# A change to a kernel

A Trainium2 kernel in raw Bass. Each change is traced through the code before it is run; then its result is given, and at the end why.

## The inputs

From the reference program:

~~~python
D_MODEL = 1024
BATCH = 1
SEQ = 256
DEPTH = 1
CHUNK = 64
HEAD_DIM = 64
N_HEADS_A = 8
N_HEADS_B = 8
D_A = N_HEADS_A * HEAD_DIM
D_B = N_HEADS_B * HEAD_DIM
D_MIX = D_A + D_B
N_LEFT_CHUNKS = 8
BAND_CHUNKS = N_LEFT_CHUNKS + 1
REL_CLIP = 128
Q_BLOCK = 128
D_FF = 2816
CONV_WIDTH = 3
LN_EPS = 1e-5
DEEPNORM_ALPHA = (2.0 * DEPTH) ** 0.25
DEEPNORM_BETA = (8.0 * DEPTH) ** -0.25
PROJ_COLS = 3 * D_A + N_HEADS_A + 3 * D_B
SPLITS = (D_A, 2 * D_A, 3 * D_A, 3 * D_A + N_HEADS_A,
          3 * D_A + N_HEADS_A + D_B, 3 * D_A + N_HEADS_A + 2 * D_B)
DEPTH_2 = 2
RET_HEADS = 4
RET_DK = 256
RET_DV = 512
RET_CHUNK = 128
MLA_HEADS = 8
MLA_NOPE = 128
MLA_ROPE = 64
MLA_V = 128
MLA_Q_RANK = 256
MLA_KV_RANK = 256
ATTN_Q_BLOCK = 128
MOBA_HEADS = 16
MOBA_DH = D_MODEL // MOBA_HEADS
MOBA_BLOCK = 256
MOBA_TOPK = 3
MOBA_Q_CHUNK = 32
ROPE_THETA = 10000.0
RMS_EPS = 1e-6
NEG = -1e30
DN_ALPHA = (2.0 * DEPTH_2) ** 0.25
DN_BETA = (8.0 * DEPTH_2) ** -0.25
N_ODD = DEPTH_2 // 2
def setup_inputs(seed=0):
    out = dict(first_inputs(seed))
    for name, value in second_inputs(seed + 1).items():
        if name != "x":
            out[name + "_2"] = value
    return out
def setup_inputs(seed=0):
    import zlib
    import numpy as np
    out = dict(_drawn_inputs(seed))
    spreads = {}
    factors = {'rel_bias': 3.554,
     'conv_b': 6.068,
     'ln2_b': 2.72,
     'q_norm_even_2': 8.0,
     'w_uq_even_2': 2.99,
     'kv_norm_even_2': 8.0}
    for name, (base, spread) in spreads.items():
        noise = np.random.default_rng([zlib.crc32(name.encode()), seed]).standard_normal(out[name].shape)
        drawn = base * np.exp(spread * noise) if base else spread * noise
        out[name] = __import__('jax').numpy.asarray(drawn.astype(out[name].dtype))
    for name, factor in factors.items():
        out[name] = (out[name] * factor).astype(out[name].dtype)
    return out
~~~

## The kernel

This version passes the check below. Parts that the changes do not touch are left out, as marked.

~~~python
from contextlib import ExitStack
import numpy as np
import concourse.bass as bass
from concourse import mybir
ALU = mybir.AluOpType
ACT = mybir.ActivationFunctionType
AX_X = mybir.AxisListType.X
F32 = mybir.dt.float32
F32R = mybir.dt.float32r
I32 = mybir.dt.int32
P = 128
S = 256
# ... lines 13 to 16 left out
FT = DFF // P
PIECE = 1024
RING = 6
RAW = 5
# ... lines 21 to 27 stand in the diff
ALPHA1 = 2.0 ** 0.25
ALPHA2 = 4.0 ** 0.25
HD = 64
SCALE_64 = HD ** -0.5
# ... lines 32 to 37 left out
C2 = float(np.float32(0.0019350051879882812))
# ... lines 39 to 41 left out
def bank_of(first, x):
    return first + x if first >= 4 else (first + x) % 4
def chunks():
    out = []
    def add(name, kind, n_units, src, tiles, who, evac, pick, **kw):
        out.append(dict(name=name, kind=kind, n=n_units, src=src, tiles=tiles, who=who, evac=evac, pick=pick, **kw))
# ... lines 48 to 53 left out
    add("f", "F", 1, "X", k8, "dve", ("forget",), ("w_in", None, cols(FA, 8)), m=8, beside=32)
    feat("kA", KA, 0, 0)
    feat("qA", QA, 0, 0)
    add("vA", "A", 4, "X", k8, "act", ("copy_tok", 0), ("w_in", None, cols(VA, 512)))
# ... lines 58 to 62 left out
    for unit in (2, 3):
        for name, c0 in (("k", KB), ("q", QB)):
            add(f"{name}B1{unit - 2}", "F", 1, "X", k8, "act", ("copy_feat", name, 1, unit, 1),
# ... lines 66 to 175 left out
JOBS = []
for h in range(8):
    JOBS.append(dict(kind="fox", s=0, h=h, qk=["f", f"kA{h // 4}", f"qA{h // 4}"], v="vA", g=None, tile=h // 2))
for h in range(8):
    u = "0" if h < 4 else f"1{h // 2 - 2}"
    JOBS.append(dict(kind="band", s=1, h=h, qk=[f"kB{u}", f"qB{u}"], v="vB", g=None, tile=4 + h // 2))
for h in range(8):
    JOBS.append(dict(kind="mla", s=0, h=h % 4, qk=["kpe", f"mlaq{h // 4}", f"mlakv{h // 4}"], v=f"mlakv{h // 4}",
                     g=f"mg{h // 4}{h // 2 % 2}", tile=h))
for h in range(16):
    JOBS.append(dict(kind="moba", s=1 - h // 8, h=h % 8, qk=[f"mk{h // 8}{h // 4 % 2}", f"mq{h // 8}{h // 4 % 2}"], v=f"mv{h // 8}",
                     g=f"mgt{h // 8}{h // 4 % 2}", tile=h // 2))
def four(j):
    return j < 12 or j >= 24
TJ = []
def new_t(src, dst, split, bank, needs, tiles=1):
    TJ.append(dict(src=src, dst=dst, split=split, bank=bank, needs=needs, tiles=tiles))
    return len(TJ) - 1
def plan():
    order, given, pending, turning = [], set(), [], []
    state = dict(hi=0, lo=0, credit=0)
    def emit(step, *gives):
        order.append(step)
        given.update(gives)
    def background():
        if pending and pending[0][0] <= given:
            _, steps, gives = pending.pop(0)
            for st in steps:
                emit(st)
            given.update(gives)
    def require(names):
        while not names <= given:
            if not pending[0][0] <= given:
                given.update(name for name, _ in turning)
                turning.clear()
            need, steps, gives = pending.pop(0)
            assert need <= given, (names - given, need - given)
            for st in steps:
                emit(st)
            given.update(gives)
    def split_to(u, parts=("hi", "lo")):
        for part in parts:
            while state[part] < min(u, NU):
                emit((f"split_{part}", state[part]))
                state[part] += 1
    def evacuate(c):
        emit(("evac", c))
        if CH[c]["evac"][0] in ("rope", "mla_q"):
            turning.append([CH[c]["name"], TURN_WAIT])
        else:
            given.add(CH[c]["name"])
    def run(name, rate, needs=lambda i: set(), early=0, between=(), tail=(), inside={}, first=0):
# ... lines 228 to 232 left out
        halves += [(i, part) for i in range(max(early, first), n - late) for part in (0, 1)]
        halves += [(i, 0) for i in range(n - late, n) if late] + [(i, 1, nn) for nn in (0, 1) for i in range(n - late, n) if late]
        split_to(ch["u0"] + early + first)
        for x, half in enumerate(halves):
            i, part = half[:2]
            u = ch["u0"] + i
# ... lines 239 to 244 stand in the diff
            if late and i == n - 1 and part == 0:
                emit(("norm_first", ch["evac"][1]))
            if late and half == (n - 1, 1, 0):
                for part_ in ("norm_mean", "norm_scale") if name != "out3" else ("norm_mean", "norm_rest"):
                    for q in range(2):
                        emit((part_, ch["evac"][1], 0, q))
                emit(("norm_half", ch["evac"][1]))
# ... lines 252 to 265 left out
            while turning and turning[0][1] <= 0:
                given.add(turning.pop(0)[0])
# ... lines 268 to 271 left out
            if x == len(halves) - 1 - (2 if late else 0):
                for st in tail:
                    emit(st)
            if x == len(halves) - 1:
                evacuate(c)
    def attention(jobs):
        firsts = list(jobs)[::2]
        of = "L1" if firsts[0] < 16 else "L2" if firsts[0] < 24 else "L3"
        def done(p):
            return {f"{of}y{JOBS[x]['tile']}" for x in (p, p + 1)}
        def gates(p):
            return {JOBS[x]["g"] for x in (p, p + 1)} - {None}
        def by_four(q, p):
# ... lines 285 to 287 left out
            at = 6 if of == "L1" else 7
            for i in range(4):
                units[at + i].append(("pt", q + i))
# ... lines 291 to 297 stand in the diff
                need[4] |= gates(p) | gates(p + 2)
                units[5].append(("ylo", p))
                gives[5] |= done(p) | done(p + 2)
            pending.extend(zip(need, units, gives))
        if of == "L3":
            for q in firsts[::2]:
                by_four(q, None if q == firsts[0] else q - 4)
            pending.append(({JOBS[q]["v"]}, [("pv", q)], set()))
            pending.append((gates(q) | gates(q + 2), [("yout", q)], set()))
            pending.append((set(), [("ylo", q)], done(q) | done(q + 2)))
            return
        if of == "L1":
            for q in (0, 4, 8):
                by_four(q, q - 4 if q else None)
            for e in (12, 14):
                s0, s1, s2, s3 = [("scores", e)], [("exp", e), ("soft", e + 1)], [("exp", e + 1), ("norm", e)], [("norm", e + 1)]
                need, gives = [set(JOBS[e]["qk"] + JOBS[e + 1]["qk"]), set(), set(), set()], [set() for _ in range(4)]
                if e == 12:
                    s0.append(("pv", 8))
                    need[0] |= {JOBS[8]["v"]}
# ... lines 318 to 324 left out
                pending.extend(zip(need, (s0, s1, s2, s3), gives))
            o, p = firsts[-2:]
            pending.append((gates(o), [("yout", o), ("ylo", o)], done(o)))
            pending.append((set(), [("pt", p), ("pt", p + 1)], set()))
            pending.append((set(), [], set()))
            pending.append(({JOBS[p]["v"]}, [("pv", p)], set()))
            pending.append((gates(p), [("yout", p)], set()))
            pending.append((set(), [("ylo", p)], done(p)))
            return
        e, o = firsts
        pending.append(({name for x in jobs for name in JOBS[x]["qk"]}, [("scores", e), ("soft", e)], set()))
        pending.append((set(), [("exp", e), ("soft", e + 1)], set()))
# ... lines 337 to 343 left out
        pending.append((set(), [("pv", o)], set()))
        pending.append((gates(o), [("yout", o)], set()))
        pending.append((set(), [("ylo", o)], done(o)))
    def retention(r):
        s = set([f"rk{r}", f"rq{r}"])
        pending.append((s, [("ret_s", r)], set()))
        pending.append((set(), [("ret_hi", r)], set()))
        pending.append((set(), [("ret_lo", r)], set()))
        pending.append((s | {f"rv{r}", f"rg{r}"}, [("ret_o", r)], set()))
        pending.extend((set(), [], set()) for _ in range(3))
        for i in (0, 2):
            t = new_t(("ry", r, i), ("S", 8 + 4 * r + i), True, 3 if i == 0 else 2, r, 2)
            pending.append((set(), [("turn", t)], {f"L2y{8 + 4 * r + i}", f"L2y{9 + 4 * r + i}"}))
    def turn_x(base, t):
        return [("turn", new_t(("x", t, q), ("X", t, q), True, 2 * t + q, base)) for q in range(2)]
    def norm_second(l, u):
        split_to(u)
        emit(("norm_mean", l, 1, 0))
        emit(("norm_mean", l, 1, 1))
        emit(("norm_scale", l, 1, 0))
        emit(("norm_scale", l, 1, 1))
        return turn_x(l + 1, 1)
    emit(("load", "start"))
    tok0, tok1 = turn_x(0, 0), turn_x(0, 1)
    emit(("warm",))
    split_to(1)
    emit(tok0[0])
    emit(tok1[0])
    emit(("split_hi", 1, 0))
    emit(("split_lo", 1, 0))
    emit(tok0[1])
    emit(tok1[1])
    emit(("mm", 0, 0))
    split_to(2)
    emit(("mm", 1, 0))
    emit(("mm", 0, 1))
    split_to(5)
    evacuate(BY["f"])
# ... lines 382 to 392 stand in the diff
    run("up01", 0, early=4, between=rest)
    first = [("turn", new_t(("up", t), ("conv", t), False, t, t, 2)) for t in (0, 1)]
    first = [first[0], ("conv", 0), first[1], ("conv", 1), ("gelu", 0)]
    for j in range(2, FT + 2):
        if j < FT:
            run(f"up{j}", 0, tail=first if j == 2 else (),
                inside={(0, 1): [("taps", j - 1)], (1, 0): [("conv", j - 1)]} if j > 2 else {})
        if j == FT:
            emit(("taps", j - 1))
            emit(("conv", j - 1))
        if j <= FT:
            emit(("gelu", j - 1))
        emit(("h_split", j - 2))
        if 14 <= j < 22 and j % 2 == 0:
            emit(("angles", j // 2 - 7))
    emit(("load", "ln", 1))
    emit(("load", "even"))
    run("down", 0, tail=turn_x(2, 0), inside={(8, 0): [("sines",)]})
    rest = norm_second(1, CH[BY["rv0"]]["u0"] + 4)
    run("rv0", 0, early=4, between=rest)
    run("mqkv", 0, early=4, inside={(2, 1): [("latent_0",)]})
    run("kpe", 0)
    run("mg00", 0)
    run("mg01", 0, inside={(1, 0): [("turn", new_t(("mn", i), ("S", 20 + i), True, i // 2, 0, 2)) for i in (0, 2)]})
    for name in ("mlaq0", "mlakv0"):
        run(name, 0)
    attention(range(16, 20))
    for name in ("rk0", "rq0", "rk1", "rq1"):
        run(name, 1)
    require({"L2y3"})
    for name in ("mg10", "mg11"):
        run(name, 0)
    for name in ("mlaq1", "mlakv1"):
        run(name, 0)
    attention(range(20, 24))
    retention(0)
    run("rg0", 1)
# ... lines 430 to 436 left out
    for name in ("rv2", "rg2"):
        run(name, 1)
    retention(3)
    require({"L2y15"})
    run("rv3", 1)
    run("rg3", 1)
    run("out2", 1, lambda i: {f"L2y{i}"}, early=2, tail=turn_x(3, 0), inside={(4, 0): [("load", "ln", 2)]})
    rest = norm_second(2, CH[BY["mv0"]]["u0"] + 4)
    run("mv0", 0, early=4, between=rest)
    for name in ("mk00", "mq00", "mgt00"):
        run(name, 0)
    attention(range(24, 40))
    for name in ("mk01", "mq01", "mgt01", "mk10", "mq10", "mk11", "mq11", "mv1", "mgt10", "mgt11"):
        run(name, 1)
    emit(("load", "ln", 3))
    run("out3", 1, lambda i: {f"L3y{i}"}, early=2)
    for part_ in ("norm_mean", "norm_scale"):
        for q in range(2):
            emit((part_, 3, 1, q))
    emit(("store",))
# ... lines 457 to 463 left out
def score_banks(n):
    return [0, 1, 2, 3] if JOBS[n]["kind"] == "mla" else [0, 3]
def pt_bank(n):
    return (0, 3, 1, 2)[n % 4] if four(n) else 2 + n % 2 if JOBS[n]["kind"] == "mla" else 1 + n % 2
def out_bank(n):
    return 3 if JOBS[n]["kind"] == "mla" else 2
BANKS = dict(pt=lambda n: [pt_bank(n)], pv=lambda n: [out_bank(n)], turn=lambda n: [TJ[n]["bank"]],
             ret_s=lambda n: [0], ret_o=lambda n: [1, 2])
DOWN = CH[BY["down"]]["u0"]
def job_banks(step):
    if step[0] == "scores":
# ... lines 475 to 481 stand in the diff
    return [(b, x) for b in whole for x in (0, 1)]
BANK_BEFORE = {}
_last = {}
# ... lines 485 to 491 left out
for _s in ORDER:
# ... lines 493 to 501 left out
    elif _s[0] == "ylo":
        _last_of = _s[1] + (3 if four(_s[1]) else 1)
        for _j in range(_s[1], _last_of + 1):
            _seen[("S", JOBS[_j]["tile"])] = ("y", _last_of // 2)
    elif _s[0] == "mm":
        FILLED[_s] = dict(_seen)
MN_TURN = [_s[1] for _s in ORDER if _s[0] == "turn" and TJ[_s[1]]["src"][0] == "mn"]
RET_TURN = {r: max((n for n in RANK if TJ[n]["src"][:2] == ("ry", r)), key=RANK.get) for r in range(4)}
# ... lines 510 to 516 stand in the diff
def constants():
    c = np.zeros((P, NCONST), np.float32)
    def put(name, a):
        c[:, CONST[name][0]:CONST[name][1]] = a
    q, k = np.arange(P)[:, None], np.arange(P)[None, :]
    tri = np.where(k <= q, 0.0, NEG).astype(np.float32)
    put("ident", np.eye(P, dtype=np.float32))
    put("causal", np.concatenate([tri, np.zeros((P, P), np.float32), tri], 1))
    put("band", np.where(k // 64 <= q // 64, 0.0, NEG).astype(np.float32))
    p = np.arange(P)
    f64 = np.float32(10000.0) ** (np.arange(0, 64, 2, dtype=np.float32) / np.float32(64))
# ... lines 528 to 533 stand in the diff
    d = np.arange(S)[None, :] - np.arange(P)[:, None]
    t = np.where(d[None] >= 0, g[:, None, None] ** np.maximum(d, 0)[None], 0.0) / 16.0
    return np.ascontiguousarray(t.transpose(1, 0, 2)).astype(np.float32)
def build(nc, t):
    with ExitStack() as ctx:
        def sb(name, shape, dt=F32):
            return ctx.enter_context(nc.sbuf_tensor(name, shape, dt))
        def sem(name):
            return ctx.enter_context(nc.semaphore(name))
        raw = sb("raw", [P, RAW, PIECE])
# ... lines 544 to 560 left out
        ptb = sb("ptb", [P, 2, 3 * P])
        ph = sb("ph", [P, 2, 3 * P], F32R)
        small = sb("small", [P, 96])
        tab = sb("tab", [P, 2, 2, S])
# ... lines 565 to 571 stand in the diff
        qpeT, kpeT = peT[:, 0:2, :], peT[:, 2:3, :]
        ptb2 = decay[:, :, :].rearrange("p h s -> p (h s)")[:, 0:6 * P].rearrange("p (b n) -> p b n", b=2)
        spare = peT[:, :, :].rearrange("p a s -> p (a s)").rearrange("p (b n) -> p b n", b=2)
        X_hi, X_lo = X[:, :, 0, :], X[:, :, 1, :]
        fox = rtmp[0:8, :, :].rearrange("p t (a s) -> p (t a) s", a=2)
        bias = gate[:, :, :, :].rearrange("p s t n -> p (s t n)").rearrange("p (h k) -> p h k", h=8)
# ... lines 578 to 601 left out
        def const(name):
            a, b = CONST[name]
            return cst[:, a:b]
        ident = const("ident")
# ... lines 606 to 611 left out
        landed = [sem(f"landed{i}") for i in range(RAW)]
        hi_done, lo_done, w_used = sem("hi_done"), sem("lo_done"), sem("w_used")
        evac_act, evac_dve = sem("evac_act"), sem("evac_dve")
        t_ready, t_hi, t_lo = sem("t_ready"), sem("t_hi"), sem("t_lo")
        sc_ready, max_done, exp_done = sem("sc_ready"), sem("max_done"), sem("exp_done")
        pt_ready, pt_copied, o_ready, y_done = sem("pt_ready"), sem("pt_copied"), sem("o_ready"), sem("y_done")
        p_done, y_hi, y_lo = sem("p_done"), sem("y_hi"), sem("y_lo")
        gap_zero, low_copied = sem("gap_zero"), sem("low_copied")
# ... lines 620 to 626 stand in the diff
        ang_done, sin_done, tab_done = sem("ang_done"), sem("sin_done"), sem("tab_done")
        ln_ready, cum_ready = sem("ln_ready"), sem("cum_ready")
        tap_act, tap_dve, gelu_done, h_done, h_hi, h_lo = (sem("tap_act"), sem("tap_dve"), sem("gelu_done"),
                                                           sem("h_done"), sem("h_hi"), sem("h_lo"))
        conv_done, half_copied = sem("conv_done"), sem("half_copied")
        pow_done, x_ready = sem("pow_done"), sem("x_ready")
        pow_in = sem("pow_in")
        mn_ready = sem("mn_ready")
        sq_done = sem("sq_done")
        half_ready = sem("half_ready")
        tile_done = sem("tile_done")
        th_done = sem("th_done")
        rope_done, kpe_turned = sem("rope_done"), sem("kpe_turned")
        rv_hi, rp_ready, rp_hi = sem("rv_hi"), sem("rp_ready"), sem("rp_hi")
        rs_ready, rp_done, ro_ready, ry_done = sem("rs_ready"), sem("rp_done"), sem("ro_ready"), sem("ry_done")
        stored = sem("stored")
        mean_off, rest_scaled, rest_added = sem("mean_off"), sem("rest_scaled"), sem("rest_added")
        qn_copied, kn_copied, raw_copied = sem("qn_copied"), sem("kn_copied"), sem("raw_copied")
        dve_chain, act_chain, pool_chain = sem("dve_chain"), sem("act_chain"), sem("pool_chain")
# ... lines 646 to 658 left out
        def chunk_waits(eng, c, banks):
            waits = {}
            for b in banks:
                if b not in CH[c]["before"]:
                    continue
# ... lines 664 to 676 left out
            for who, n in waits.items():
                eng.wait_ge(who, n)
        def wait_chunk_evac(eng, name):
            ch = CH[BY[name]]
            eng.wait_ge(evac_act if ch["who"] == "act" else evac_dve, ch["count"])
        def after_waits(eng, ch):
            if ch.get("after_job"):
                eng.wait_ge(y_lo, ch["after_job"] // 2)
            if ch.get("after_ret"):
                eng.wait_ge(ry_done, ch["after_ret"])
# ... lines 687 to 689 left out
        def place(n):
            return job[:, TJ[n]["bank"], :]
        def out_of(j, i):
            return job[:, 1 + i // 2, S:] if four(j) else job[:, 2, 0:S]
        def ptbuf(j):
            return ptb2[:, j % 2, :] if JOBS[j]["kind"] != "mla" and j // 2 % 2 else ptb[:, j % 2, :]
        def row(j):
            return j % 4
        def logits(j):
            if four(j):
                b = 3 * (j % 2)
                return (job[:, b, 3 * P:], job[:, 1 + j % 2, 0:S]) if j % 4 >= 2 else (job[:, b, 0:P], job[:, b, P:3 * P])
            b = j % 4 if JOBS[j]["kind"] == "mla" else score_banks(j)[j % 2]
            return job[:, b, 0:P], job[:, b, P:3 * P]
        def probs(j):
            if j // 2 % 2 == 0:
                return pr[:, j % 2, :]
            return rot[:, j % 2, 0:3 * P] if JOBS[j]["kind"] == "mla" else spare[:, j % 2, :]
# ... lines 708 to 713 stand in the diff
                    wait_chunk_evac(eng, "down")
                elif kind == "scores":
                    eng.wait_ge(max_done, n + (4 if four(n) or JOBS[n]["kind"] == "mla" else 2))
                elif kind == "pt":
                    eng.wait_ge(pt_copied, n + 1)
                elif kind == "pv" and JOBS[n]["g"]:
                    eng.wait_ge(y_done, n // 2 - (6 if four(n) else 7))
                elif kind == "pv":
                    eng.wait_ge(y_lo, n // 2 + (2 if four(n) else 1))
                elif kind == "ret_s":
                    eng.wait_ge(rp_ready, n + 1)
                elif kind == "ret_o":
                    eng.wait_ge(ry_done, n + 1)
                elif TJ[n]["src"][0] == "up":
                    eng.wait_ge(conv_done, TJ[n]["src"][1] + 1)
                elif TJ[n]["split"]:
                    eng.wait_ge(t_lo, SPLIT_RANK[n] + 1)
                else:
                    eng.wait_ge(t_hi, RANK[n] + 1)
        def load_x(eng, tt, q):
            v = slice(q * 512, (q + 1) * 512)
            eng.dma_start(res[:, tt, v], t["x"][0, tt * P:(tt + 1) * P, v]).then_inc(x_in[2 * tt + q], 16)
        @block.sync
        def _(sp):
            def load_piece(u):
                n = piece_size(u)
                if u >= RAW:
                    sp.wait_ge(lo_done, u - RAW + 1)
                sp.dma_start(raw[:, u % RAW, 0:n], t["w"][u, :, 0:n]).then_inc(landed[u % RAW], 16)
            for step in ORDER:
                if step == ("load", "start"):
                    sp.dma_start(ident, t["const"][:, 0:P]).then_inc(ident_in, 16)
                    for tt, q in ((0, 0), (0, 1), (1, 1)):
                        load_x(sp, tt, q)
                    sp.dma_start(raw[:, 1, 512:1024], t["w"][1, :, 512:1024]).then_inc(landed[1], 16)
                    sp.wait_ge(x_in[2], 16)
# ... lines 750 to 757 stand in the diff
                        sp.wait_ge(y_lo, 8)
                        sp.dma_start(decay[:], t["decay"]).then_inc(even_in, 16)
# ... lines 760 to 766 stand in the diff
                elif step == ("store",):
                    for i in range(2 * NT):
                        tt, q = divmod(i, 2)
                        if tt == 0:
                            sp.wait_ge(rest_added, 2 * q + 2)
                        else:
                            sp.wait_ge(x_ready, 2 * NT * 3 + q + 1)
                        sp.dma_start(t["out"][0, tt * P:(tt + 1) * P, q * 512:(q + 1) * 512],
                                     res[:, tt, q * 512:(q + 1) * 512]).then_inc(stored, 16)
            sp.wait_ge(stored, 16 * 2 * NT)
        @block.tensor
        def _(pe):
# ... lines 779 to 793 left out
            def mm(step):
                u, part, whole = step[1], step[2], len(step) == 3
# ... lines 796 to 799 left out
                kind, b0, tiles = ch["kind"], ch["bank"], ch["tiles"]
                if u == DOWN:
                    bank_free(pe, step)
# ... lines 803 to 865 left out
                    wait_operand(step, ch, [("S", k) for k in tiles])
# ... lines 867 to 901 left out
            def scores(step):
# ... lines 903 to 913 left out
                for tt, nk in ((0, P), (1, S)):
# ... lines 915 to 917 left out
                    for part in parts:
                        first, final = part == parts[0], part == parts[-1]
# ... lines 920 to 991 left out
            def ret_s(step):
                r = step[1]
                s = 1 - r // 2
                pe.wait_ge(rope_done, max(ROPES.index(BY[f"r{x}{r}"]) for x in "qk") + 1)
                bank_free(pe, step)
                b = 2 * (r % 2)
                for e in range(2):
                    nc.tensor.matmul(job[:, 0, 0:S], kT[s][:, b + e, 0:P], qT[s][:, b + e, :], start=e == 0, stop=e == 1)
                for e in range(2):
                    last = nc.tensor.matmul(job[:, 0, S:S + P], kT[s][:, b + e, P:S], qT[s][:, b + e, P:S],
                                            start=e == 0, stop=e == 1)
                last.then_inc(rs_ready, 1)
            def ret_o(step):
# ... lines 1005 to 1007 left out
                bank_free(pe, step)
                v_hi, v_lo = ret_values(r)
                for tt, x, b, start, stop in ((0, 0, 0, True, True), (1, 0, 1, True, False), (1, 1, 2, False, True)):
# ... lines 1011 to 1016 stand in the diff
                    nc.tensor.matmul(acc[:, 3, 0:256], rtmp[:, 1, 256:256 + P], rtmp[:, 1, 256:512], start=True, stop=True)
# ... lines 1018 to 1023 stand in the diff
                    scores(step)
                elif step[0] == "pt":
                    pt(step)
# ... lines 1027 to 1035 left out
            c, _ = PIECES[u]
            return "beside" in CH[c]
        def beside(u):
            ch = CH[PIECES[u][0]]
# ... lines 1040 to 1045 stand in the diff
            tile = JOBS[j]["tile"]
            if JOBS[j]["kind"] == "mla" or four(j):
                return S_hi[:, tile:tile + 2, :], S_lo[:, tile:tile + 2, :], yb[:, :].rearrange("p (k s) -> p k s", k=2)
            return S_hi[:, tile, :], S_lo[:, tile, :], yb[:, j // 2 % 2 * S:(j // 2 % 2 + 1) * S]
        def outs_of(j):
            if four(j):
                return job[:, 1:3, S:]
            if JOBS[j]["kind"] == "mla":
                return job[:, 3, :].rearrange("p (k s) -> p k s", k=2)
            return job[:, 2, 0:S]
# ... lines 1056 to 1083 left out
        def _(act):
            def split(u):
                n = piece_size(u)
                act.wait_ge(landed[u % RAW], 16 * (u // RAW + 1))
                if slot_free(u) is not None:
                    act.wait_ge(w_used, slot_free(u))
                if low_beside(u):
                    high, _, src = beside(u)
                    if u == 0:
                        act.wait_ge(gap_zero, 1)
                    nc.scalar.activation(high, src, ACT.Copy).then_inc(hi_done, 1)
                    return
                nc.scalar.activation(home(u, "hi")[:, 0:n], raw[:, u % RAW, 0:n], ACT.Copy).then_inc(hi_done, 1)
# ... lines 1097 to 1103 left out
            def turn(n):
                if TJ[n]["src"][0] == "up":
                    act.wait_ge(t_ready, RANK[n] + 1)
                    first, last = taps(TJ[n]["src"][1], place(n))
                    first.then_inc(t_hi, 1)
# ... lines 1109 to 1112 left out
                nc.scalar.activation(hi, src, ACT.Copy).then_inc(t_hi, 1)
            def evac(c):
# ... lines 1115 to 1131 left out
                if kind == "copy_feat":
                    _, which, s, first, units = e
# ... lines 1134 to 1136 left out
                elif kind == "up_tok":
                    nc.scalar.activation(rot[:, :, :], acc[:, b0:b0 + 2, :], ACT.Copy).then_inc(evac_act, 1)
                elif kind == "ret_v":
                    nc.scalar.activation(ret_values(e[1])[0], acc[:, b0:b0 + 2, :], ACT.Copy).then_inc(rv_hi, 1)
                elif kind == "copy_tok":
                    nc.scalar.activation(vv[e[1]][:, :, :], acc[:, b0:b0 + 2, :], ACT.Copy).then_inc(evac_act, 1)
                elif kind == "mla_kv":
# ... lines 1144 to 1146 left out
                    nc.scalar.activation(vv[0][:, :, :], acc[:, b0 + 2:b0 + 4, :], ACT.Copy).then_inc(evac_act, 1)
# ... lines 1148 to 1161 left out
                elif kind == "forget":
                    nc.scalar.activation(fox[:, 1, :], acc[32:40, b0, 0:S], ACT.Copy).then_inc(low_copied, 1)
                    wait_chunk_evac(act, "f")
                    for i, (a, f, kw) in enumerate(((0, ACT.Abs, {}), (1, ACT.Exp, dict(scale=-1.0)),
                                                    (1, ACT.Ln, dict(bias=1.0)))):
                        nc.scalar.activation(fox[:, 1, :], fox[:, a, :], f, **kw).then_inc(ln_ready, 1)
# ... lines 1168 to 1185 left out
            def pt(j):
# ... lines 1187 to 1193 left out
                nc.scalar.activation(ptbuf(j), job[:, pt_bank(j), 0:3 * P], ACT.Copy).then_inc(pt_copied, 1)
            def yout(j):
                hi, _, y = y_dest(j)
                n = 2 if four(j) else 1
                if JOBS[j]["g"]:
                    act.wait_ge(y_done, j // 2 + n - 8)
                    nc.scalar.activation(hi, y, ACT.Copy).then_inc(y_hi, n)
                else:
                    act.wait_ge(o_ready, j // 2 + n)
                    nc.scalar.activation(hi, outs_of(j), ACT.Copy).then_inc(y_hi, n)
# ... lines 1204 to 1206 left out
            def ret_hi(r):
# ... lines 1208 to 1210 left out
                nc.scalar.activation(ph[:, 0, :], ptb[:, r % 2, :], ACT.Copy).then_inc(rp_hi, 1)
            def latent_0():
                ch = CH[BY["mqkv"]]
                act.wait_ge(tile_done, 1)
                nc.scalar.activation(latent[:, 0, :], acc[:, ch["bank"], :], ACT.Copy).then_inc(raw_copied, 1)
# ... lines 1216 to 1219 left out
            def norm_rest(q):
# ... lines 1221 to 1223 left out
                nc.scalar.activation(res[:, 0, v], res[:, 0, v], ACT.Copy, scale=rstd[:, 0:1]).then_inc(rest_scaled, 1)
            def gelu(j):
                act.wait_ge(conv_done, j + 1)
                nc.scalar.activation(gel[j % 2], conv[j % 2][:, 1, :], ACT.Gelu_apprx_tanh).then_inc(gelu_done, 1)
# ... lines 1228 to 1233 stand in the diff
            act.dma_start(bforget, t["b_forget"]).then_inc(bf_in, 16)
            for step in ORDER:
                if step == ("split_hi", 1, 0):
                    act.wait_ge(half_landed, 16)
                    nc.scalar.activation(w_hi[:, 1, 0:512], raw[:, 1, 0:512], ACT.Copy).then_inc(half_hi, 1)
                elif step == ("split_hi", 1):
                    act.wait_ge(landed[1], 16)
# ... lines 1241 to 1246 stand in the diff
                    evac(step[1])
                elif step[0] == "exp":
                    exp(step[1])
# ... lines 1250 to 1265 left out
                elif step[0] == "sines":
                    act.wait_ge(ang_done, 1)
                    sign = const("sign")
                    nc.scalar.activation(tab[:, 0, :, :], cos_arg, ACT.Sin)
                    nc.scalar.activation(tab[:, 1, 0, :], sin_arg[:, 0, :], ACT.Sin, scale=sign)
# ... lines 1271 to 1273 left out
        def _(dve):
            chained = [0]
            def link(ins):
                chained[0] += 1
                ins.then_inc(dve_chain, 1)
                dve.wait_ge(dve_chain, chained[0])
            def split(u):
# ... lines 1281 to 1284 left out
                if low_beside(u):
                    high, low, src = beside(u)
                    nc.vector.tensor_tensor(low, src, high.bitcast(F32), ALU.subtract).then_inc(lo_done, 1)
                    return
                nc.vector.tensor_tensor(home(u, "lo")[:, 0:n], raw[:, u % RAW, 0:n],
                                        home(u, "hi")[:, 0:n].bitcast(F32), ALU.subtract).then_inc(lo_done, 1)
            def turn(n):
                if TJ[n]["split"]:
                    hi, lo, src = t_dest(n)
                    dve.wait_ge(t_hi, RANK[n] + 1)
                    nc.vector.tensor_tensor(lo, src, hi.bitcast(F32), ALU.subtract).then_inc(t_lo, 1)
# ... lines 1296 to 1306 left out
                    nc.vector.tensor_tensor(both, both, acc[:, ch["bank"], 0:S], ALU.add).then_inc(evac_dve, 1)
# ... lines 1308 to 1331 left out
            def convolve(j, up):
                dve.wait_ge(tap_act, j + 1)
                for lag in (1, 2):
                    for i in range(2):
                        o = conv[j % 2][:, i, lag:S]
                        last = nc.vector.scalar_tensor_tensor(o, up[:, i * S:i * S + S - lag], cvp[:, 2 - lag, i, j:j + 1], o,
# ... lines 1338 to 1341 left out
            def evac(c):
# ... lines 1343 to 1361 left out
                elif kind == "ret_v":
                    hi, lo = ret_values(e[1])
                    dve.wait_ge(rv_hi, e[1] + 1)
                    nc.vector.tensor_tensor(lo, acc[:, b0:b0 + 2, :], hi.bitcast(F32), ALU.subtract).then_inc(evac_dve, 1)
                elif kind == "norm":
                    norm_last(c)
                elif kind == "rms":
# ... lines 1369 to 1376 left out
                    for tt in range(NT):
                        for x in range(2):
                            v = slice(x * 256, (x + 1) * 256)
                            last = nc.vector.scalar_tensor_tensor(latent[:, tt, v], latent[:, tt, v],
# ... lines 1381 to 1383 left out
                elif kind == "forget":
                    dve.wait_ge(bf_in, 16)
                    dve.wait_ge(low_copied, 1)
                    nc.vector.scalar_tensor_tensor(fox[:, 0, :], acc[0:8, b0, 0:S], bforget, fox[:, 1, :], ALU.add, ALU.add)\
# ... lines 1388 to 1392 left out
            def forgotten():
                wait_chunk_evac(dve, "f")
                dve.wait_ge(ln_ready, 3)
                link(nc.vector.scalar_tensor_tensor(fox[:, 2, :], fox[:, 0, :], 0.0, fox[:, 1, :], ALU.min, ALU.subtract))
# ... lines 1397 to 1410 stand in the diff
                band = const("band").unsqueeze(1).to_broadcast([P, 8, P])
                nc.vector.tensor_scalar(bias[:, :, 0:P], bias[:, :, 0:P], 1.0 / SCALE_64, None, ALU.mult)
                link(nc.vector.scalar_tensor_tensor(bias[:, :, P:S], bias[:, :, P:S], 1.0 / SCALE_64, band, ALU.mult, ALU.add))
            def soft(j):
                jb = JOBS[j]
# ... lines 1416 to 1424 left out
                if j == 0:
                    dve.wait_ge(const_in, 16)
                first, rest = const("causal")[:, 0:P], const("causal")[:, P:3 * P]
                if jb["kind"] == "band":
                    first, rest = bias[:, jb["h"], P:S], bias[:, jb["h"], :]
                elif jb["kind"] == "fox":
                    first, rest = corner[:, jb["h"], :], forgot[jb["h"] // 4][:, jb["h"] % 4, :]
                nc.vector.tensor_tensor_reduce(x[:, 0:P], sc[0], first, -scale, 3e38, ALU.add, ALU.min, neg_max[:, b, 0:1])
                nc.vector.tensor_tensor_reduce(x[:, P:3 * P], sc[1], rest, -scale, 3e38, ALU.add, ALU.min,
                                               neg_max[:, b, 1:2]).then_inc(max_done, 1)
            def norm(j):
                b = row(j)
                dve.wait_ge(exp_done, j + 1)
                link(nc.vector.reciprocal(rinv[:, b, :], rsum[:, b, :]))
# ... lines 1439 to 1442 left out
            def yout(j):
                jb = JOBS[j]
# ... lines 1445 to 1450 left out
                wait_chunk_evac(dve, JOBS[j + 2 * n - 1]["g"])
# ... lines 1452 to 1460 left out
            def h_split(j):
                dve.wait_ge(h_hi, j + 1)
                nc.vector.tensor_tensor(S_lo[:, j, :], hh[j % 2], S_hi[:, j, :].bitcast(F32), ALU.subtract).then_inc(h_lo, 1)
# ... lines 1464 to 1468 left out
                        last = nc.vector.tensor_scalar(ang[:, e, :], posf, const("freq")[:, e:e + 1], None, ALU.mult)
# ... lines 1470 to 1483 left out
            def norm_sum(c, tt, q):
                ch = CH[c]
                last = nc.vector.scalar_tensor_tensor(
# ... lines 1487 to 1508 left out
            def norm_mean(l, tt, q):
                v = slice(q * 512, (q + 1) * 512)
                dve.wait_ge(ln_g_in, 16 * (l + 1))
                last = nc.vector.scalar_tensor_tensor(res[:, tt, v], res[:, tt, v], mv[:, tt, 0:1], gb[:, 1, v],
# ... lines 1513 to 1523 left out
            def ret_s(r):
# ... lines 1525 to 1530 left out
                nc.vector.tensor_tensor(ptb[:, r % 2, 0:S], job[:, 0, 0:S], decay[:, r, :], ALU.mult)
                nc.vector.tensor_tensor(ptb[:, r % 2, S:S + P], job[:, 0, S:S + P], decay[:, r, 0:P], ALU.mult)\
                    .then_inc(rp_ready, 1)
            def ret_lo(r):
                dve.wait_ge(rp_hi, r + 1)
                nc.vector.tensor_tensor(ph[:, 1, :], ptb[:, r % 2, :], ph[:, 0, :].bitcast(F32), ALU.subtract).then_inc(rp_done, 1)
            def ret_o(r):
                dve.wait_ge(ro_ready, r + 1)
                for tt in range(NT):
                    last = nc.vector.bn_stats(stats[:, tt, 0, :], job[:, 1 + tt, :])
                link(last)
                for tt in range(NT):
                    last = nc.vector.bn_aggr(mv[:, tt, :], stats[:, tt, 0, :])
                link(last)
# ... lines 1545 to 1548 left out
                for tt in range(NT):
                    last = nc.vector.tensor_scalar(ryb[:, tt, :], job[:, 1 + tt, :], mv[:, tt, 0:1], rstd[:, tt:tt + 1],
                                                   ALU.subtract, ALU.mult)
                link(last)
                wait_chunk_evac(dve, f"rg{r}")
                nc.vector.tensor_tensor(ryb[:, :, :], ryb[:, :, :], gate[:, 1 - r % 2, :, :], ALU.mult).then_inc(ry_done, 1)
            for step in ORDER:
                if step == ("split_lo", 1, 0):
                    dve.wait_ge(half_hi, 1)
                    nc.vector.tensor_tensor(w_lo[:, 1, 0:512], raw[:, 1, 0:512], w_hi[:, 1, 0:512].bitcast(F32),
                                            ALU.subtract).then_inc(half_lo, 1)
                elif step == ("split_lo", 1):
                    dve.wait_ge(hi_done, 2)
                    nc.vector.tensor_tensor(w_lo[:, 1, 512:1024], raw[:, 1, 512:1024], w_hi[:, 1, 512:1024].bitcast(F32),
                                            ALU.subtract).then_inc(lo_done, 1)
                elif step[0] == "split_lo":
                    split(step[1])
                elif step[0] == "turn":
                    turn(step[1])
                elif step[0] == "evac":
# ... lines 1569 to 1577 stand in the diff
                    norm(step[1])
                elif step[0] == "yout":
                    yout(step[1])
                elif step[0] == "ylo":
                    ylo(step[1])
                elif step[0] == "conv":
                    j = step[1]
                    convolve(j, job[:, j, :] if j < 2 else rtmp[:, j % 2, :]).then_inc(conv_done, 1)
# ... lines 1586 to 1601 left out
                elif step[0] == "ret_o":
                    ret_o(step[1])
        @block.gpsimd
        def _(pool):
# ... lines 1606 to 1611 stand in the diff
                i = POW.index(key)
                pool.wait_ge(pow_in, i + 1)
                nc.gpsimd.tensor_tensor(rstd[:, a:b], rstd_in[:, a:b], half_neg[:, 0:b - a], ALU.pow).then_inc(pow_done, 1)
            def norm_rest(i):
# ... lines 1616 to 1618 left out
            for step in ORDER:
                if step[0] == "evac":
                    e = CH[step[1]]["evac"]
                    if e[0] == "norm":
# ... lines 1623 to 1634 stand in the diff
                    if step[3] == 0:
                        pool.wait_ge(ln_b_in, 16 * 4)
                        norm_rest(0)
                        norm_rest(1)
# ... lines 1639 to 1649 left out
                elif step[0] == "load" and step[1] == "ln":
                    l = step[2]
                    pool.wait_ge(*((max_done, 16), (x_ready, 2 * NT), (ry_done, 3), (y_lo, 16))[l])
                    pool.dma_start(gb[:, 1, :], t["ln_gain"][l].partition_broadcast(P)).then_inc(ln_g_in, 16)
                    pool.wait_ge(*((max_done, 16), (x_ready, 2 * NT), (ry_done, 4), (y_lo, 20))[l])
                    pool.dma_start(gb[:, 0, :], t["ln_bias"][l].partition_broadcast(P)).then_inc(ln_b_in, 16)
                elif step == ("load", "even"):
                    pool.wait_ge(y_lo, 8)
                    pool.dma_start(rgain, t["rms_gain"].partition_broadcast(P)).then_inc(rg_in, 16)
def lay_out(inputs):
    a = {k: np.asarray(v) for k, v in inputs.items()}
    w = np.zeros((NU, P, PIECE), np.float32)
    for u, (c, i) in enumerate(PIECES):
        ch = CH[c]
        name, rows, cols = ch["pick"]
# ... lines 1665 to 1669 left out
        kind = ch["kind"]
        if kind in ("F", "W"):
# ... lines 1672 to 1709 left out
~~~

## The check

Each version is built for the chip and then run in the instruction-level simulator with its race detector on. The run must end, and the outputs must be finite and agree with the reference within bounds. A version can fail by a data race, a semaphore race, a deadlock, NaN or inf, wrong values, a read of memory that it has not written, or a refusal by the build. The simulator fills memory that was never written with NaN and refuses most reads of bytes that still belong to an earlier tile. The race detector takes semaphore waits and drains, with what follows from them, as order. Queue order serves between TensorE's matmuls and transposes, except in the row-tile case below; on another engine it does not order a compute instruction's write after an earlier compute instruction's read, whatever the distance. It also counts as data races, when nothing orders them, two engines on one PSUM bank and 32-partition quadrant, reads included; two matmuls from different row tiles of one tiling mode into one bank and quadrant; and two Pool instructions in which different Q7 cores both read or both write the same 16 partitions, the cores being counted from each operand's start partition. A wait on an engine's compute instruction covers its earlier compute instructions. Most reads of SBUF or PSUM bytes last written under another tensor's name are refused, padding included.

## Change 1, to the kernel above

~~~diff
--- before.py
+++ after.py
@@ -21,7 +21,6 @@
 AHEAD = 4
 LATE = dict(out1=6, down=6, out2=6, out3=6)
 TURN_WAIT = 4
-HELD = 11
 NEG = -1e30
 LN_EPS = 1e-5
 RMS_EPS = 1e-6
@@ -239,6 +238,7 @@
             require(needs(i))
             for st in inside.get(half, ()):
                 emit(st)
+                given.add(st[0])
             if between and half in ((early - 1, 0), (0, 1)):
                 emit(between[half[1]])
             emit(("mm", ch["u0"] + i) + half[1:])
@@ -291,7 +291,7 @@
             if of == "L3":
                 units.append([])
             need, gives = [set() for _ in units], [set() for _ in units]
-            need[0] = {name for x in range(q, q + 4) for name in JOBS[x]["qk"]}
+            need[0] = {name for x in range(q, q + 4) for name in JOBS[x]["qk"]} | ({"begin"} if q == 0 else set())
             if p is not None:
                 need[0] |= {JOBS[p]["v"]}
                 units[4].insert(1, ("yout", p))
@@ -382,11 +382,13 @@
     emit(("forgotten",))
     emit(("mm", 1, 1))
     split_to(2 + AHEAD)
-    for name in ("kA0", "qA0", "vA"):
-        run(name, 0, first=name == "kA0", inside={(2, 1): [("bias",)]} if name == "vA" else {})
+    emit(("cum_split",))
+    for name in ("kA0", "qA0"):
+        run(name, 0, first=name == "kA0")
     attention(range(0, 16))
+    run("vA", 1.2, inside={(1, 0): [("spread",)], (1, 1): [("mask",)], (3, 0): [("begin",)]})
     for name in ("kA1", "qA1", "kB0", "qB0", "vB", "kB10", "qB10", "kB11", "qB11"):
-        run(name, 1.25 if "B1" in name else 1.2)
+        run(name, 1.25 if "B1" in name else 1.2, inside={(1, 0): [("bias",)]} if name == "qA1" else {})
     emit(("load", "ln", 0))
     run("out1", 1.25, lambda i: {f"L1y{i}"}, tail=turn_x(1, 0))
     rest = norm_second(0, CH[BY["up01"]]["u0"] + 3)
@@ -475,7 +477,9 @@
         return [(b, x) for b in range(4) for x in range(1 + (b in (0, 3)))] if four(step[1]) else [(b, x) for b in score_banks(step[1]) for x in (0, 1)]
     if step[0] == "pv" and four(step[1]):
         return [(1, 1), (2, 1)]
-    if step[0] == "mm":
+    if step[0] == "spread":
+        whole = [0, 1, 2, 3]
+    elif step[0] == "mm":
         whole = [2 * step[2], 2 * step[2] + 1] if step[1] == DOWN else []
     else:
         whole = BANKS[step[0]](step[-1]) if step[0] in BANKS else []
@@ -510,7 +514,7 @@
 CONST = {}
 _at = 0
 for _name, _n in (("ident", P), ("causal", 3 * P), ("band", P),
-                  ("freq", 2), ("sign", 1)):
+                  ("freq", 2), ("sign", 1), ("pick", 8)):
     CONST[_name] = (_at, _at + _n)
     _at += _n
 NCONST = _at
@@ -528,6 +532,7 @@
     f256 = np.float32(10000.0) ** np.linspace(0, 1, 128, dtype=np.float32)
     put("freq", np.stack([1.0 / f64[p % 64 // 32 * 16 + p % 16], 1.0 / f256], 1).astype(np.float32))
     put("sign", np.where(p % 32 < 16, -1.0, 1.0)[:, None])
+    put("pick", np.where((p[:, None] % 32 == np.arange(8)[None, :]) & (p[:, None] < 64), 1.0, 0.0))
     return c
 def decay_table():
     g = 1.0 - 2.0 ** (-5.0 - np.arange(4, dtype=np.float64))
@@ -565,7 +570,7 @@
         cvp = sb("cvp", [P, 4, 2, FT])
         forgot = [x[:, :, :].rearrange("p t (h s) -> p (t h) s", s=S) for x in (rot, ryb)]
         corner = tab[:, :, :, :].rearrange("p a b (h n) -> p (a b h) n", n=P)
-        cum_dram = nc.dram_tensor("cum", (8, S), F32, kind="Internal").ap()
+        cum, pick = ph[0:40, 0, 0:S], ph[0:40, 1, 0:8]
         acc = ctx.enter_context(nc.psum_tensor("acc", [P, 8, 512], F32))
         job = acc[:, 4:8, :]
         yb = ryb[:, 0, :]
@@ -620,7 +625,8 @@
         const_in, ident_in, bias_in = sem("const_in"), sem("ident_in"), sem("bias_in")
         half_landed, half_hi, half_lo = sem("half_landed"), sem("half_hi"), sem("half_lo")
         x_in = [sem(f"x_in{i}") for i in range(2 * NT)]
-        cum_done, cum_out = sem("cum_done"), sem("cum_out")
+        cum_hi, cum_lo, spread_out = sem("cum_hi"), sem("cum_lo"), sem("spread_out")
+        row_copied, mask_done = sem("row_copied"), sem("mask_done")
         pos_in, bf_in, conv_in = sem("pos_in"), sem("bf_in"), sem("conv_in")
         ln_g_in, ln_b_in, even_in, rg_in = sem("ln_g_in"), sem("ln_b_in"), sem("even_in"), sem("rg_in")
         first_done, half_done = sem("first_done"), sem("half_done")
@@ -708,6 +714,10 @@
         def bank_free(eng, step):
             for before in BANK_BEFORE[step]:
                 kind, n = before[0], before[-1]
+                if kind == "spread":
+                    eng.wait_ge(row_copied, 2)
+                    eng.wait_ge(mask_done, 2)
+                    continue
                 if kind == "mm" and n == 0:
                     eng.wait_ge(pow_in, POW.index(("norm", 1, 0)) + 1)
                 elif kind == "mm":
@@ -750,8 +760,6 @@
                     for u in range(2, RAW):
                         load_piece(u)
                 elif step[0] == "split_lo":
-                    if step == ("split_lo", HELD - RAW):
-                        sp.wait_ge(cum_out, 16 * 2)
                     if len(step) == 2 and step[1] + RAW < NU:
                         load_piece(step[1] + RAW)
                     if step[1] == CH[BY["down"]]["u0"] - 24:
@@ -760,7 +768,7 @@
                         sp.dma_start(posi, t["positions_2"].partition_broadcast(P)).then_inc(pos_in, 16)
                     if step == ("split_lo", 2):
                         sp.dma_start(cst[:, P:], t["const"][:, P:]).then_inc(const_in, 16)
-                    elif step[1] == 4:
+                    elif step[1] == 14:
                         sp.dma_start(bias[:, :, :], t["bias"]).then_inc(bias_in, 16)
                     elif step[1] == 12:
                         sp.dma_start(cvp[:], t["conv"]).then_inc(conv_in, 16)
@@ -1011,6 +1019,13 @@
                     q = slice(b * P, (b + 1) * P)
                     last = three(job[:, 1 + tt, :], ph[:, 0, q], ph[:, 1, q], v_hi[:, x, :], v_lo[:, x, :], start, stop)
                 last.then_inc(ro_ready, 1)
+            def spread(step):
+                pe.wait_ge(cum_lo, 1)
+                bank_free(pe, step)
+                for h in range(8):
+                    last = nc.tensor.matmul(job[:, h // 2, h % 2 * S:(h % 2 + 1) * S], pick[:, h:h + 1].to_broadcast([40, P]),
+                                            cum[:, :], start=True, stop=True)
+                last.then_inc(spread_out, 1)
             def warm():
                 pe.wait_ge(half_ready, 1)
                 for _ in range(4):
@@ -1018,6 +1033,8 @@
             for step in ORDER:
                 if step[0] == "warm":
                     warm()
+                elif step[0] == "spread":
+                    spread(step)
                 elif step[0] == "mm":
                     mm(step)
                 elif step[0] == "scores":
@@ -1040,6 +1057,8 @@
             low, m = ch["beside"], ch["m"]
             w = home(u, "hi")[:, 0:KT * (low + m)].rearrange("p (k m) -> p k m", k=KT)
             return w[:, :, 0:m], w[:, :, low:low + m], raw[:, u % RAW, 0:piece_size(u)].rearrange("p (k m) -> p k m", k=KT)
+        def spread_rows(i):
+            return job[:, 2 * i:2 * i + 2, :].rearrange("p b (a s) -> p (b a) s", a=2)
         def wait_acc(eng, c):
             eng.wait_ge(w_used, CH[c]["u0"] + CH[c]["n"])
         def y_dest(j):
@@ -1228,6 +1247,17 @@
             def h_split(j):
                 act.wait_ge(h_done, j + 1)
                 nc.scalar.activation(S_hi[:, j, :], hh[j % 2], ACT.Copy).then_inc(h_hi, 1)
+            def cum_split():
+                act.wait_ge(const_in, 16)
+                nc.scalar.activation(pick[:, :], const("pick")[0:40, :], ACT.Copy)
+                act.wait_ge(gap_zero, 2)
+                act.wait_ge(cum_ready, 1)
+                nc.scalar.activation(cum[0:8, :], fox[:, 2, :], ACT.Copy).then_inc(cum_hi, 1)
+            def fox_rows():
+                act.wait_ge(spread_out, 1)
+                nc.scalar.activation(forgot[0][:, :, 0:P], spread_rows(0)[:, :, 0:P], ACT.Copy).then_inc(row_copied, 1)
+                act.wait_ge(mask_done, 1)
+                nc.scalar.activation(forgot[1][:, :, 0:P], spread_rows(1)[:, :, 0:P], ACT.Copy).then_inc(row_copied, 1)
             act.dma_start(raw[:, 0, 0:piece_size(0)], t["w"][0, :, 0:piece_size(0)]).then_inc(landed[0], 16)
             load_x(act, 1, 0)
             act.dma_start(raw[:, 1, 0:512], t["w"][1, :, 0:512]).then_inc(half_landed, 16)
@@ -1241,6 +1271,10 @@
                     nc.scalar.activation(w_hi[:, 1, 512:1024], raw[:, 1, 512:1024], ACT.Copy).then_inc(hi_done, 1)
                 elif step[0] == "split_hi":
                     split(step[1])
+                elif step[0] == "cum_split":
+                    cum_split()
+                elif step[0] == "mask":
+                    fox_rows()
                 elif step[0] == "turn":
                     turn(step[1])
                 elif step[0] == "evac":
@@ -1397,14 +1431,19 @@
                 dve.wait_ge(half_ready, 1)
                 link(nc.vector.tensor_tensor_scan(fox[:, 0, :], fox[:, 3, :], fox[:, 2, :], 0.0, ALU.mult, ALU.add))
                 nc.vector.tensor_scalar(fox[:, 2, :], fox[:, 0, :], -1.0 / SCALE_64, None, ALU.mult).then_inc(cum_ready, 1)
+            def cum_split():
+                dve.wait_ge(cum_hi, 1)
+                nc.vector.tensor_tensor(cum[32:40, :], fox[:, 2, :], cum[0:8, :].bitcast(F32), ALU.subtract).then_inc(cum_lo, 1)
             def fox_mask():
-                dve.wait_ge(cum_out, 16 * 2)
+                dve.wait_ge(spread_out, 1)
                 dve.wait_ge(const_in, 16)
                 tri = const("causal")[:, 0:P].unsqueeze(1).to_broadcast([P, 4, P])
-                for i in range(2):
-                    nc.vector.tensor_tensor(corner[:, 4 * i:4 * i + 4, :], forgot[i][:, :, 0:P], tri, ALU.add)
-                    last = nc.vector.tensor_tensor(forgot[i][:, :, P:S], forgot[i][:, :, P:S], tri, ALU.add)
-                link(last)
+                nc.vector.tensor_tensor(forgot[1][:, :, P:S], spread_rows(1)[:, :, P:S], tri, ALU.add).then_inc(mask_done, 1)
+                dve.wait_ge(row_copied, 1)
+                nc.vector.tensor_tensor(forgot[0][:, :, P:S], spread_rows(0)[:, :, P:S], tri, ALU.add).then_inc(mask_done, 1)
+                nc.vector.tensor_tensor(corner[:, 0:4, :], forgot[0][:, :, 0:P], tri, ALU.add)
+                dve.wait_ge(row_copied, 2)
+                link(nc.vector.tensor_tensor(corner[:, 4:8, :], forgot[1][:, :, 0:P], tri, ALU.add))
             def rel_bias():
                 dve.wait_ge(bias_in, 16)
                 dve.wait_ge(const_in, 16)
@@ -1569,9 +1608,12 @@
                     evac(step[1])
                 elif step[0] == "forgotten":
                     forgotten()
+                elif step[0] == "cum_split":
+                    cum_split()
+                elif step[0] == "mask":
+                    fox_mask()
                 elif step[0] == "bias":
                     rel_bias()
-                    fox_mask()
                 elif step[0] == "soft":
                     soft(step[1])
                 elif step[0] == "norm":
@@ -1606,6 +1648,7 @@
             nc.gpsimd.memset(rtmp[:, 1, 256:512], 1.0).then_inc(half_ready, 1)
             gap = w_hi[:, 0, 0:40 * KT].rearrange("p (k m) -> p k m", k=KT)[:, :, 8:32]
             nc.gpsimd.memset(gap.bitcast(F32), 0.0).then_inc(gap_zero, 1)
+            nc.gpsimd.memset(cum[0:32, :].bitcast(F32), 0.0).then_inc(gap_zero, 1)
             nc.gpsimd.memset(half_neg, -0.5).then_inc(pool_chain, 1)
             pool.wait_ge(pool_chain, 1)
             def power(key, a, b):
@@ -1623,12 +1666,6 @@
                         power(("norm", e[1], 1), 1, 2)
                     elif e[0] == "rms":
                         power(("rms",), 0, 4)
-                    elif e[0] == "forget":
-                        pool.wait_ge(cum_ready, 1)
-                        pool.dma_start(cum_dram, fox[:, 2, :]).then_inc(cum_done, 16)
-                        pool.wait_ge(cum_done, 16)
-                        for i in range(2):
-                            pool.dma_start(forgot[i], cum_dram[4 * i:4 * i + 4, :].partition_broadcast(P)).then_inc(cum_out, 16)
                 elif step[0] == "norm_first":
                     power(("norm", step[1], 0), 0, 1)
                 elif step[0] == "norm_rest":
~~~

### Trace

**Step 1. Hunks in order.**
- `HELD` is removed.
- `run` adds each inside step's name to `given`.
- `need[0]` of the first attention group gains `"begin"`.
- `cum_split` is emitted after `split_to(2 + AHEAD)`. Attention is queued before `vA`, and `spread`, `mask`, `begin` sit inside `vA`. `bias` moves into `qA1`.
- `job_banks` gives `spread` job banks 0-3.
- A constant `pick` of 8 columns is added.
- The DRAM tensor `cum` becomes `ph[0:40, 0, 0:S]`, and `pick` is `ph[0:40, 1, 0:8]`.
- Semaphores `cum_hi, cum_lo, spread_out, row_copied, mask_done` replace `cum_done, cum_out`.
- `bank_free` gains a `spread` branch.
- Sync loses the `cum_out` wait, and the bias DMA moves from split 4 to split 14.
- PE gains `spread`, ACT gains `cum_split` and `fox_rows`, DVE gains `cum_split` and a new `fox_mask`.
- Pool gains a memset of `cum[0:32]` and loses the DRAM round trip.

**Step 2. The selector's arithmetic.** `pick` is 1 where `p % 32 == h` and `p < 64`. Cut to 40 rows, column h has ones at rows h and 32+h. `cum` holds the high part in rows 0-7 and the low part in rows 32-39. For h=0 the matmul sums rows 0 and 32, for h=3 rows 3 and 35, for h=7 rows 7 and 39. The column is broadcast to 128 stationary columns, so every output partition holds hi+lo of head h. Output: h=0 goes to bank 0 columns 0-255, h=3 to bank 1 columns 256-511, h=7 to bank 3 columns 256-511. `spread_rows(0)` views banks 0-1 as four rows of 256 and `spread_rows(1)` views banks 2-3, which matches heads 0-3 and 4-7. The values agree with what the DMA used to broadcast.

**Step 3. Are all 40 contraction rows written?** Rows 0-31 come from Pool's `memset(cum[0:32, :].bitcast(F32), 0.0).then_inc(gap_zero, 1)`. Rows 0-7 are then overwritten by ACT after `act.wait_ge(gap_zero, 2)`. Rows 32-39 are the DVE subtraction. All 40 rows of `pick` come from the ACT copy, and `cst[:, P:]` is loaded by the DMA behind `const_in`. No stale NaN row remains among the 40.

**Step 4. Order of that chain.** ACT waits `const_in`, `gap_zero` 2 and `cum_ready` 1, then increments `cum_hi`. DVE waits `cum_hi` and writes rows 32-39 from `fox[:, 2, :]`, whose own write is covered through `cum_ready` and `cum_hi`. PE waits `cum_lo`, which reaches back through `cum_hi` to the `pick` copy and the memset. Could `wait_ge(gap_zero, 1)` at unit 0 be met by the second memset? Both increments come from Pool. Each core takes its share of the second only after its share of the first, and completion needs all cores, so value 1 means the gap. Both memsets start at partition 0, so each core keeps its own 16 partitions.

**Step 5. Legality.** DVE's two SBUF inputs, `fox[:, 2, :]` and `cum[0:8, :]`, both start at partition 0; only the output starts at 32. Matmul operands are both F32R, start at partition 0, with N=256 fp32, half a bank. The zero step in the stationary operand's free dimension is a plain element step. Memset through a bitcast of F32R data is the form the gap beside the forget weights uses, and PE reads that too. In `fox_mask` only one input is in PSUM, and Pool touches none. Merging b and a in `spread_rows` has strides 512 and 256, which combine.

**Step 6. Two groups with `start=True` in one bank.** The second clears the written-bits of the first. Each group is a single matmul with `stop=True`, and nothing accumulates later, so the data stay. All eight use the same row position, so no row-tile clash arises.

**Step 7. Banks before `spread`.** The earlier users are the four x turns in banks 2t+q, i.e. 0-3, all with `split` True. `bank_free` gives `t_lo`, and DVE's low part itself waited for `t_hi`. `warm` writes `acc` bank 3, outside `job` (acc 4-7). The loop that fills `BANK_BEFORE` is partly left out; the printed `job_banks` returns all eight halves.

**Step 8. ACT and DVE after `spread_out`.** ACT reads banks 0-1 into `forgot[0][:, :, 0:P]` while DVE reads banks 2-3 into `forgot[1][:, :, P:S]`. ACT then waits `mask_done` 1 before banks 2-3, and DVE waits `row_copied` 1 before banks 0-1. The second pair is again on different banks. Does the second DVE read meet the first ACT read? `row_copied` 1 is attached to that ACT copy. No bank collision. There is no cycle either: each first access waits on PE only.

**Step 9. Readers of the result.** `corner[0:4]` reads ACT's half after `row_copied` 1, and `corner[4:8]` after `row_copied` 2. The closing `link` waits for the last DVE instruction, which covers the masked halves. `soft` then reads both on DVE. `scores` 0 takes all banks and waits `row_copied` 2 and `mask_done` 2; a later `pv` on halves (1,1), (2,1) gets the same pair.

**Step 10. Plan order.** Can `scores` 0 precede `spread`? `need[0]` holds `"begin"`, added only at half (3,0) of `vA`, after (1,0) and (1,1). `vA` has four units, so all three keys occur. `("begin",)` has no printed handler. The other added names such as `"bias"` or `"turn"` name no chunk in the printed needs.

**Step 11. The bias move.** Could DVE reach `rel_bias` before `split_lo` 14 is in order? With 256-column features at two units each, f is 0, `kA0` 1-2, `qA0` 3-4, `vA` 5-8, `kA1` 9-10, `qA1` 11-12. At half (1,0) of `qA1` the unit is 12, and splits run about `AHEAD` = 4 further, past 14. The exact split lines are left out. Band jobs 8-11 need `qB0`, which runs after `qA1`, so `soft(8)` follows `rel_bias`.

**Step 12. Removed waits and reuse.** `HELD` only delayed piece 11; slot reuse stays guarded by `lo_done`. The Pool waits leave with the DMAs they served. `ph` is next written in the printed code by `ret_hi`, which depends on much later PE work, hence after `spread`. ACT's `const_in` wait needs the DMA at split 2, long before `cum_split`, so it does not block.

**Step 13. Weighing.** No failure was followed to its end. The riskiest new access is the crossed reading of job banks by ACT and DVE, closed by `act.wait_ge(mask_done, 1)` and `dve.wait_ge(row_copied, 1)`. What remains open is the left-out bank bookkeeping and the split distance for `bias`. The version is expected to pass.

Verdict before the run: it passes the check (chance of passing: 82 in 100).

### Result

The version passed the check. It also gave the right result on a Trainium2 chip.

## Why change 1 passed

A near version failed with a data race:

~~~text
PsumBankConflict: PSUM bank conflict (core 0): DVE READ(acc) and the earlier Activation READ(acc) both use PSUM bank 4, partitions 0-31, and nothing orders them: the earlier instruction is Activation instruction #29 and engine DVE is only synchronized with Activation instructions through #27.
Prior Instruction I-5939 : ACT Activation wait:S[spread_out]>=1 out=[dt.float32@rot_set:[[1024, 128], [256, 4], [1, 128]]] in=[dt.float32@acc_set+2048:[[4096, 128], [256, 4], [1, 128]], 0, 1, 0] func=ActivationFunctionType.Copy 
[cut]
~~~

From that version to this one:

~~~diff
--- before.py
+++ after.py
@@ -716,6 +716,6 @@
                 kind, n = before[0], before[-1]
                 if kind == "spread":
-                    eng.wait_ge(row_copied, 1)
-                    eng.wait_ge(mask_done, 1)
+                    eng.wait_ge(row_copied, 2)
+                    eng.wait_ge(mask_done, 2)
                     continue
                 if kind == "mm" and n == 0:
@@ -1256,7 +1256,7 @@
             def fox_rows():
                 act.wait_ge(spread_out, 1)
-                for i in range(2):
-                    last = nc.scalar.activation(forgot[i][:, :, 0:P], spread_rows(i)[:, :, 0:P], ACT.Copy)
-                last.then_inc(row_copied, 1)
+                nc.scalar.activation(forgot[0][:, :, 0:P], spread_rows(0)[:, :, 0:P], ACT.Copy).then_inc(row_copied, 1)
+                act.wait_ge(mask_done, 1)
+                nc.scalar.activation(forgot[1][:, :, 0:P], spread_rows(1)[:, :, 0:P], ACT.Copy).then_inc(row_copied, 1)
             act.dma_start(raw[:, 0, 0:piece_size(0)], t["w"][0, :, 0:piece_size(0)]).then_inc(landed[0], 16)
             load_x(act, 1, 0)
@@ -1439,10 +1439,10 @@
                 dve.wait_ge(const_in, 16)
                 tri = const("causal")[:, 0:P].unsqueeze(1).to_broadcast([P, 4, P])
-                for i in range(2):
-                    nc.vector.tensor_tensor(corner[:, 4 * i:4 * i + 4, :], spread_rows(i)[:, :, 0:P], tri, ALU.add)
-                    last = nc.vector.tensor_tensor(forgot[i][:, :, P:S], spread_rows(i)[:, :, P:S], tri, ALU.add)
-                last.then_inc(mask_done, 1)
-                dve.wait_ge(mask_done, 1)
+                nc.vector.tensor_tensor(forgot[1][:, :, P:S], spread_rows(1)[:, :, P:S], tri, ALU.add).then_inc(mask_done, 1)
                 dve.wait_ge(row_copied, 1)
+                nc.vector.tensor_tensor(forgot[0][:, :, P:S], spread_rows(0)[:, :, P:S], tri, ALU.add).then_inc(mask_done, 1)
+                nc.vector.tensor_tensor(corner[:, 0:4, :], forgot[0][:, :, 0:P], tri, ALU.add)
+                dve.wait_ge(row_copied, 2)
+                link(nc.vector.tensor_tensor(corner[:, 4:8, :], forgot[1][:, :, 0:P], tri, ALU.add))
             def rel_bias():
                 dve.wait_ge(bias_in, 16)
~~~

The easiest place to break is the evacuation of `spread`'s output. ACT and DVE both become ready on `spread_out` and both read all four job banks. The deciding rule is that two engines may not use one PSUM bank and 32-partition quadrant at once, reads included. The check states it, and the Trainium skill's PSUM page measures it on trn2.

In the near version ACT looped over `spread_rows(i)` from i=0, and DVE did the same, with no wait between them. The message names ACT's I-5939, reading `acc_set+2048`. 2048 / 512 = 4, so this is acc bank 4, job bank 0, copied into `rot_set`, i.e. `forgot[0]`. The printed part does not name the DVE instruction; likely it is the first `corner` read of `spread_rows(0)`.

Here the engines start on opposite halves: ACT on acc banks 4-5, DVE on 6-7. ACT crosses after `act.wait_ge(mask_done, 1)`, DVE after `dve.wait_ge(row_copied, 1)`. `corner` is now built from the SBUF copies, so DVE reads each PSUM half only once. With two increments on each semaphore, `bank_free` waits for 2 and 2 before PE reuses the banks.

The trace in hindsight. The forecast was right. Step 8 decided it, and its cross waits are exactly what the near version lacked.

False details:
- Step 8, "each first access waits on PE only": DVE also has `dve.wait_ge(const_in, 16)`. That wait is met by the DMA at split 2, long before `mask` in the order, so still no cycle.
- Step 9, a later `pv` "gets the same pair": `pt` takes whole banks 0, 3, 1, 2 for jobs 0-3 and precedes `pv`, so `pv`'s halves (1,1), (2,1) likely follow `pt`. The table's loop is left out.
- Step 12, "`HELD` only delayed piece 11": the wait stood on the sync queue, so it held everything after it there too.

Steps 7, 11 and 12 leaned on left-out lines: bank bookkeeping, split distance and other writers of `ph`. The pass settles these for the check, and the correct chip run agrees.

To carry over. When a change lets ACT and DVE both evacuate PSUM after one PE semaphore, list each engine's banks in order and find the wait before each crossing, counting reads against reads. Then check that the wait before bank reuse covers the last read of each reader, directly or through another engine's wait.
